# A change to a kernel

A Trainium2 kernel in raw Bass. Each change is traced through the code before it is run; then its result is given, and at the end why.

## The inputs

From the reference program:

~~~python
D_MODEL = 1024
BATCH = 1
SEQ = 256
DEPTH = 1
HEAD_DIM = 128
HEADS_PER_GROUP = 4
ATTN_GROUPS = ((128, 1), (512, 4), (2048, 16))
N_ATTN_GROUPS = len(ATTN_GROUPS)
ATTN_HEADS = HEADS_PER_GROUP * N_ATTN_GROUPS
ATTN_QK_WIDTH = ATTN_HEADS * HEAD_DIM
ATTN_OUT_WIDTH = HEADS_PER_GROUP * HEAD_DIM
BLOCK = 128
ROPE_THETA = 500000.0
ROPE_DIM = HEAD_DIM // 4
SSM_WIDTH = 512
SSM_GROUP = 16
SSM_GROUPS = SSM_WIDTH // SSM_GROUP
SSM_STATE = 64
DT_MIN = 0.001
DT_MAX = 0.1
D_FF = -(-8 * D_MODEL // (3 * 256)) * 256
PLE_DIM = 256
EPS = 1e-6
IN_WIDTH = 3 * ATTN_QK_WIDTH + SSM_WIDTH + 2 * D_MODEL
DEPTH_2 = 2
GRID_W = 64
CTX_LEN = 256
N_MIXERS = 4
Q_BLOCK = 128
ROPE_THETA_2 = 10000.0
NORM_EPS = 1e-6
CONV_WIDTH = 31
CONV_PAD = CONV_WIDTH // 2
GQA_HEADS = 16
GQA_KV_HEADS = 4
GQA_GROUP = GQA_HEADS // GQA_KV_HEADS
GQA_HEAD_DIM = D_MODEL // GQA_HEADS
POOL_WINDOWS = (2, 4, 8, 16)
POOL_GROUP = D_MODEL // len(POOL_WINDOWS)
MLA_HEADS = 16
MLA_NOPE = 64
MLA_V = 64
def setup_inputs(seed=0):
    out = dict(first_inputs(seed))
    for name, value in second_inputs(seed + 1).items():
        if name != "x":
            out[name + "_2"] = value
    return out
def setup_inputs(seed=0):
    import zlib
    import numpy as np
    out = dict(_drawn_inputs(seed))
    spreads = {}
    factors = {'g_mix': 3.822,
     'a_re': 8.0,
     'a_im': 3.353,
     'log_dt': 3.443,
     'b_re': 4.783,
     'b_im': 4.719,
     'c_re': 4.659,
     'c_im': 4.687,
     'ctx_2': 4.027,
     'norm1_g_2': 5.177,
     'conv_b_dw_2': 8.0,
     'conv_ln_g_2': 5.015,
     'conv_ln_b_2': 8.0,
     'gqa_q_norm_2': 8.0,
     'gqa_k_norm_2': 8.0}
    for name, (base, spread) in spreads.items():
        noise = np.random.default_rng([zlib.crc32(name.encode()), seed]).standard_normal(out[name].shape)
        drawn = base * np.exp(spread * noise) if base else spread * noise
        out[name] = __import__('jax').numpy.asarray(drawn.astype(out[name].dtype))
    for name, factor in factors.items():
        out[name] = (out[name] * factor).astype(out[name].dtype)
    return out
~~~

## The kernel

This version passes the check below. Parts that the changes do not touch are left out, as marked.

~~~python
from contextlib import ExitStack
import numpy as np
import concourse.bass as bass
from concourse import mybir
ALU = mybir.AluOpType
ACT = mybir.ActivationFunctionType
F32 = mybir.dt.float32
F32R = mybir.dt.float32r
I32 = mybir.dt.int32
AX_X = mybir.AxisListType.X
P = 128
TR = 8
D = 1024
KD = D // P
T1 = 256
HD = 128
NHG = 4
# ... lines 18 to 47 left out
MODS = 48
# ... lines 49 to 53 left out
def each_block(eng, phase, body, roll=True, first=0):
# ... lines 55 to 70 left out
MOD_ORDER = [0, 1, 2, 4, 5, 3]
MOD_BANK = [6, 6, 6, 6, 4, 2]
TURN_BANK = [7, 7, 7, 7, 5, 7]
# ... lines 74 to 77 left out
def program(nc, I, out):
    ctx = ExitStack()
    with ctx:
        def sb(name, shape, dt=F32):
            return ctx.enter_context(nc.sbuf_tensor(name, shape, dt))
        def sem(name):
            return ctx.enter_context(nc.semaphore(name))
# ... lines 85 to 87 left out
        ahi = sb("ahi", [P, 4096], F32R)
        alo = sb("alo", [P, 4096], F32R)
        X = sb("X", [P, 2, KD, T1])
        cst = sb("cst", [P, CW])
        C = {}
# ... lines 93 to 97 left out
        rstd = sb("rstd", [P, 512])
        sp = sb("sp", [P, 24, 16])
        mods = sb("mods", [P, 2, MODS, 2])
        amul = sb("amul", [P, 8, 2])
# ... lines 102 to 104 left out
        def area(start, n):
            return A[:, start:start + n]
# ... lines 107 to 150 left out
        cacc = area(0, 4096).rearrange("p (c s t) -> p c s t", c=KD, s=2)
        stage = area(4096, 4 * 2 * PADW).rearrange("p (r m s t) -> p r m s t", r=2, m=2, s=2)
        sgc = area(6400, 1024).rearrange("p (r w) -> p r w", r=2)
# ... lines 154 to 160 stand in the diff
        modrow = [rstd[:, :].rearrange("p (r w) -> p r w", r=2), mw1]
# ... lines 162 to 171 left out
        pb = [ctx.enter_context(nc.psum_tensor(f"bank{n}", [P, 512], F32)) for n in range(8)]
# ... lines 173 to 196 left out
        ctx_summed = sem("ctx_summed")
        ctx_std = sem("ctx_std")
        sq_ready = sem("sq_ready")
        sq_used = sem("sq_used")
        std_ready = sem("std_ready")
        rstd_ready = sem("rstd_ready")
        n_ready = sem("n_ready")
        nhi_ready = sem("nhi_ready")
        nlo_ready = sem("nlo_ready")
# ... lines 206 to 254 left out
        u_ready = sem("conv_in_ready")
# ... lines 256 to 262 stand in the diff
        lstd_ready = sem("ln_std_ready")
        lnx_ready = sem("ln_scaled_ready")
        lns_ready = sem("ln_silu_ready")
        lny_ready = sem("ln_silu_product_ready")
        lnhi_ready = sem("ln_hi_ready")
        lnlo_ready = sem("ln_lo_ready")
# ... lines 269 to 321 left out
        def _(sync):
            def load(phase, p):
# ... lines 324 to 327 left out
                sync.dma_start(dst, src).then_inc(landed[p.k], 16)
            def load_mod(layer, t):
                ring_, landed_ = (modraw1, modraw1_landed) if layer else (modraw, modraw_landed)
                n = len(landed_)
                if t >= n:
                    sync.wait_ge(modraw_used, layer * HALVES + t - n + 1)
# ... lines 334 to 336 left out
                sync.dma_start(dst, I["w_mod"][layer][P * c:P * c + P, D * m:D * m + D]).then_inc(landed_[t % n], 16)
            def load_taps(c):
                if c == 0:
                    sync.wait_ge(evac["ple"], 4)
                    sync.wait_ge(sq_used, 3 * 4)
# ... lines 342 to 345 left out
            for name, _ in PHASES:
# ... lines 347 to 358 left out
                if name == "out":
# ... lines 360 to 362 left out
                    sync.dma_start(X[:, 1, :, :], I["ctx"]).then_inc(ctx_landed, 16)
# ... lines 364 to 412 left out
            for u in range(4):
                sync.wait_ge(evac["ff2b"], 2 * (u + 1))
                sync.dma_start(out[:, 2 * u:2 * u + 2, :], X[:, 0, 2 * u:2 * u + 2, :]).then_inc(out_stored, 16)
            sync.wait_ge(out_stored, 64)
        NU = [4, 4, 4, 8, 8, 8, 4]
        NBASE = [sum(NU[:r]) for r in range(8)]
        NSQ = [4, 4, 4, 4, 8, 8, 4]
        SQBASE = [sum(NSQ[:r]) for r in range(8)]
        SQ_AT = [0, 8704, 8704, 14336, 0, 0, 0]
        SUM_BANK = [7, 0, 0, 2, 7, 7, 7]
        NB_AT = [4096, 10752, 10752, 16384, 4096, 4096, 4096]
        def unit(t, r, u):
            return t[:, 0, 2 * u:2 * u + 2, :] if NSQ[r] == 4 else t[:, :, u, :]
        def ring(at, u):
            return area(at + 512 * (u % 4), 512).rearrange("p (a t) -> p a t", a=2)
        def flat(at, u):
            return area(at + 512 * (u % 4), 512)
        def squares(act, r, waits):
            act.activation(stat[:, 40 + r:41 + r], epsb, ACT.Sqrt)
            for u in range(NSQ[r]):
                for s, v in waits(u):
                    act.wait_ge(s, v)
# ... lines 435 to 465 stand in the diff
        epsb = stat[:, 60:61]
        def pw1_bank(l):
            return 2 * (l % 3)
        def half(bank, m):
            return pb[bank][:, 256 * m:256 * m + 256]
# ... lines 471 to 477 left out
        def _(act):
            chain = [0]
            def link(ins):
                chain[0] += 1
                ins.then_inc(ach, 1)
                act.wait_ge(ach, chain[0])
            def hi(p_b, q, k):
# ... lines 485 to 487 left out
                act.activation(whi[:, k % 2, :], raw[:, kk, :], ACT.Copy).then_inc(whi_ready, 1)
# ... lines 489 to 494 left out
            for b in range(2):
# ... lines 496 to 499 left out
                act.activation(whi[:, b, :], raw[:, b, :], ACT.Copy).then_inc(whi_ready, 1)
# ... lines 501 to 503 left out
            act.activation(scc[:, 0:16], C["cc"], ACT.Sigmoid).then_inc(scc_ready, 1)
# ... lines 505 to 533 left out
            def attention_out(n):
                c0 = 2048 + 256 * (n // 2) + 128 * (n % 2)
                act.wait_ge(o_done, n + 1)
                act.activation(ahi[:, c0:c0 + 128], pb[6][:, 0:128], ACT.Copy).then_inc(ohi_ready, 1)
# ... lines 538 to 591 left out
            def after_glu(l):
                p = Pos(FIRST["glu"] + l, l)
                ahead(p)
                if l % 2:
# ... lines 596 to 598 left out
                    for s in range(2):
                        act.activation(glus[:, 512 * s:512 * s + 512], pb[(4 if l == 1 else 0) + s][:, :],
                                       ACT.Sigmoid).then_inc(gsig_ready, 1)
# ... lines 602 to 622 left out
            def act_ffn(p):
                ahead(p)
                if p.least % 2 == 0:
# ... lines 626 to 628 left out
                    act.activation(sg1[:, p.least // 2 % 2, :], pb[p.k][:, :], ACT.Sigmoid).then_inc(sig_ready, 1)
# ... lines 630 to 651 left out
            act.activation(ahi[:, 3584:4096], pin, ACT.Copy).then_inc(phi_ready, 1)
            for u in range(4):
                act.wait_ge(evac["down"], u + 1)
                act.activation(ahi[:, 512 * u:512 * u + 512].rearrange("p (a t) -> p a t", a=2),
                               X[:, 0, 2 * u:2 * u + 2, :], ACT.Copy).then_inc(xhi_ready, 1)
            last_ahead("down")
            ph[0] = "ple"
            for l in range(5):
# ... lines 660 to 662 left out
                if l == 0:
                    for s in range(4):
                        c = act.activation(plep[:, 512 * s:512 * s + 512], pb[s][:, :], ACT.Copy)
                    c.then_inc(plep_ready, 1)
                else:
                    act.activation(area(8704 + 512 * (l - 1), 512), pb[3 + l][:, :], ACT.Sigmoid).then_inc(sig_ready, 1)
                if l == 1:
                    act.wait_ge(ctx_landed, 16)
# ... lines 671 to 685 stand in the diff
                if h >= 2:
                    act.wait_ge(conv_done, 2 * h - 2)
                shift_copies(act, h, 0)
            def convolved(c):
                act.wait_ge(conv_done, c + 1)
                act.activation(cacc[:, c, :, :], pb[4 + c % 2][:, :].rearrange("p (s t) -> p s t", s=2), ACT.Identity,
                               bias=C["convb"][:, c:c + 1]).then_inc(conv_out, 1)
            def act_pw1(p):
# ... lines 694 to 697 left out
                if p.least % 2:
                    act.wait_ge(block_done, p.b + 1)
                    for m in range(2):
# ... lines 701 to 703 left out
                        act.activation(sgc[:, m, :], pb[pw1_bank(p.least) + m][:, :], ACT.Sigmoid).then_inc(sig_ready, 1)
# ... lines 705 to 712 left out
            for u in range(KD):
                act.wait_ge(cen_ready, u + 1)
                if u >= 4:
                    act.wait_ge(vsum_done, u - 3)
# ... lines 717 to 735 stand in the diff
            def relus(p):
# ... lines 737 to 739 left out
                for m in range(1 if one else 2):
                    if one:
                        n, w = p.l, 32 + p.l
                        par, src = (p.least % 2), pb[p.k]
                        first = p.least < 2
                    else:
                        n, w = p.l * 2 + m, p.l * 2 + m
                        par, src = m, pb[2 * p.k + m]
                        first = p.least < 1
                    if not first:
                        act.wait_ge(hid_sq, w - 1)
                    act.activation(rl[:, par, :], src[:, :], ACT.Relu).then_inc(relu_ready, 1)
# ... lines 752 to 758 stand in the diff
                    if p.least == COUNT[name] - 1:
# ... lines 760 to 778 left out
            down2("ff2a", 0, 1024, 0)
# ... lines 780 to 786 stand in the diff
                n = UNITS[e]
                act.activation(gsq[:, 512 * n:512 * n + 512], area(512 * n, 512), ACT.Square).then_inc(gq_sq, 1)
            def head_std(e):
                n = UNITS[e]
                act.wait_ge(gq_ms, e + 1)
                act.activation(gsq[:, 512 * n:512 * n + 512], pb[MS_BANK[e]][:, :], ACT.Sqrt, scale=1.0 / 64,
                               bias=epsb).then_inc(gq_std, 1)
# ... lines 794 to 816 left out
            def gexp(i):
                for b in range(2):
# ... lines 819 to 821 left out
                    act.activation(pg[:, i % 2, b, :], pb[2 * (i % 2) + b][:, :], ACT.Exp,
                                   bias=stat[:, 16 + 2 * (i % 2) + b:17 + 2 * (i % 2) + b], scale=0.125,
# ... lines 824 to 831 left out
            def gout(c):
                act.wait_ge(o_done, TR + 2 * c + 2)
                act.activation(ahi[:, 256 * c:256 * c + 256], pb[6 + c % 2][:, 0:256], ACT.Copy).then_inc(ohi_ready, 1)
# ... lines 835 to 842 left out
            each_block(act, "wo", but_last("wo"))
# ... lines 844 to 850 stand in the diff
        def _(dve):
            chain = [0]
            def link(ins):
                chain[0] += 1
                ins.then_inc(dch, 1)
                dve.wait_ge(dch, chain[0])
            def lo(p_b, k):
                dve.wait_ge(whi_ready, p_b + 3)
                dve.tensor_tensor(wlo[:, k % 2, :], raw[:, (k + 2) % 4, :], whi[:, k % 2, :].bitcast(F32),
                                  ALU.subtract).then_inc(wlo_ready, 1)
# ... lines 861 to 874 left out
            def exact_exp(dst, a, k, r, bits):
# ... lines 876 to 884 left out
                for c in (1 / 120, 1 / 24, 1 / 6, 0.5, 1.0, 1.0):
                    link(dve.tensor_tensor(dst, dst, r, ALU.mult))
                    link(dve.tensor_scalar(dst, dst, c, None, ALU.add))
                link(dve.tensor_tensor(dst, dst, bits, ALU.mult))
# ... lines 889 to 892 left out
            exact_exp(dt_, C["ldt"], sp[:, 2, :], sp[:, 3, :], sp[:, 4, :])
            link(dve.tensor_tensor(th, C["li"], dt_, ALU.mult))
# ... lines 895 to 913 stand in the diff
                dve.wait_ge(whi_ready, b + 1)
                dve.tensor_tensor(wlo[:, b, :], raw[:, b, :], whi[:, b, :].bitcast(F32), ALU.subtract)\
                   .then_inc(wlo_ready, 1)
            dve.wait_ge(scc_ready, 1)
            dve.tensor_tensor(scc[:, 0:16], scc[:, 0:16], C["cc"], ALU.mult).then_inc(silu_ready, 1)
# ... lines 919 to 947 left out
            dve.wait_ge(nlo_ready, 4)
# ... lines 949 to 980 left out
            def rotate(n):
# ... lines 982 to 991 left out
                dve.tensor_tensor(part, part, rotb, ALU.add).then_inc(roped, 1)
# ... lines 993 to 1067 left out
            def mix_lo(j):
                dve.wait_ge(mixhi_ready, j + 1)
                dve.tensor_tensor(alo[:, 512 * j:512 * j + 512], mix[:, 512 * j:512 * j + 512],
                                  ahi[:, 512 * j:512 * j + 512].bitcast(F32), ALU.subtract).then_inc(mixlo_ready, 1)
            for l in range(2):
# ... lines 1073 to 1076 left out
                for s in range(2):
# ... lines 1078 to 1080 left out
                    dve.tensor_tensor(m, m, glut[:, 512 * n:512 * n + 512], ALU.add).then_inc(mix_ready, 1)
# ... lines 1082 to 1127 left out
            for u in range(4):
                dve.wait_ge(xhi_ready, u + 1)
                dve.tensor_tensor(alo[:, 512 * u:512 * u + 512].rearrange("p (a t) -> p a t", a=2),
                                  X[:, 0, 2 * u:2 * u + 2, :],
                                  ahi[:, 512 * u:512 * u + 512].bitcast(F32).rearrange("p (a t) -> p a t", a=2),
                                  ALU.subtract).then_inc(xlo_ready, 1)
            last_ahead("down")
            ph[0] = "ple"
            for l in range(5):
                p = Pos(FIRST["ple"] + l, l)
                if l:
# ... lines 1139 to 1141 left out
                    dve.wait_ge(plep_ready, 1)
                    link(dve.tensor_tensor(s, s, plep[:, 512 * u:512 * u + 512], ALU.mult))
# ... lines 1144 to 1149 stand in the diff
                gb = g.unsqueeze(2).broadcast_to([P, 8, 2])
                link(dve.scalar_tensor_tensor(amul[:, :, :], sc, 1.0, gb, ALU.add, ALU.mult))
# ... lines 1152 to 1179 stand in the diff
                if p.least % 2:
# ... lines 1181 to 1185 left out
                    for m in range(2):
                        c = p.l - 1 + m
                        dve.wait_ge(sig_ready, 15 + c + 1)
                        dve.tensor_tensor(stage[:, h % 2, m, :, 15:15 + T1],
                                          sgc[:, m, :].rearrange("p (s t) -> p s t", s=2),
                                          pb[pw1_bank(p.least - 1) + m][:, :].rearrange("p (s t) -> p s t", s=2),
                                          ALU.mult).then_inc(u_ready, 1)
# ... lines 1193 to 1217 stand in the diff
                                                ALU.mult, ALU.add)
# ... lines 1219 to 1248 left out
            def head_norm(e):
                n = UNITS[e]
                x, rs = area(512 * n, 512), gsq[:, 512 * n:512 * n + 512]
# ... lines 1252 to 1254 left out
                dve.scalar_tensor_tensor(x, x, g, rs, ALU.mult, ALU.mult).then_inc(gq_n, 1)
            def head_rotate(e):
# ... lines 1257 to 1272 left out
                dve.tensor_tensor(part, a, b, ALU.add).then_inc(gq_ready, 1)
# ... lines 1274 to 1296 left out
            def glo(c):
                dve.wait_ge(ohi_ready, TR + c + 1)
                dve.tensor_tensor(alo[:, 256 * c:256 * c + 256], pb[6 + c % 2][:, 0:256],
                                  ahi[:, 256 * c:256 * c + 256].bitcast(F32), ALU.subtract).then_inc(olo_ready, 1)
# ... lines 1301 to 1329 left out
        def _(pool):
            chain = [0]
            def link(ins):
                chain[0] += 1
                ins.then_inc(pch, 1)
# ... lines 1335 to 1341 stand in the diff
            for n in range(1, 8):
# ... lines 1343 to 1346 left out
                pool.tensor_tensor(powers[:, n, 0, :], a, b, ALU.subtract)
# ... lines 1348 to 1368 left out
            def turn_forward(j):
# ... lines 1370 to 1377 left out
                pool.tensor_tensor(h_s[:, j % 2, 1, :], q1[:, 1, :], q2[:, 0, :], ALU.add).then_inc(h_ready, 1)
# ... lines 1379 to 1386 left out
            for c in range(4):
                pool.wait_ge(yhi_ready, c + 1)
                pool.tensor_tensor(alo[:, 3072 + 256 * c:3328 + 256 * c], u_s[:, c, :],
                                   ahi[:, 3072 + 256 * c:3328 + 256 * c].bitcast(F32), ALU.subtract)\
                    .then_inc(ylo_ready, 1)
            for n in range(8):
# ... lines 1393 to 1399 stand in the diff
                    pool.wait_ge(hhi_ready, n + l + 1)
                    pool.tensor_tensor(alo[:, at + w * s:at + w * s + w], h[:, w * l:w * l + w],
                                       ahi[:, at + w * s:at + w * s + w].bitcast(F32), ALU.subtract)\
# ... lines 1403 to 1405 left out
            pool.tensor_tensor(alo[:, 3584:4096], pin, ahi[:, 3584:4096].bitcast(F32), ALU.subtract)\
                .then_inc(plo_ready, 1)
            pool.wait_ge(evac["ple"], 4)
            for r in range(2):
# ... lines 1410 to 1421 stand in the diff
                        pool.wait_ge(relu_ready, 2 * i + (n + m + 1))
                        pool.tensor_tensor(hid[:, bass.ds(1024 * i + 512 * m, 512)], rl[:, m, :], rl[:, m, :],
                                           ALU.mult).then_inc(hid_sq, 1)
            squares_of(0, 0, 30)
# ... lines 1426 to 1432 stand in the diff
                pool.wait_ge(whi_ready, b + 3)
# ... lines 1434 to 1440 stand in the diff
            hidden_lo(27, 2, 16, 512, hid, 2048)
        @block.tensor
        def _(pe):
            def three(out_, w_hi, w_lo, a_hi, a_lo, start, stop, **kw):
                pe.matmul(out_, w_hi, a_hi, start=start, stop=False, **kw)
                pe.matmul(out_, w_hi, a_lo, start=False, stop=False, **kw)
                return pe.matmul(out_, w_lo, a_hi, start=False, stop=stop, **kw)
            def tiles(p, kn):
                w = BLK // kn
                return (t[:, p.k % 2, :].rearrange("p (c m) -> p c m", c=kn) for t in (whi, wlo)), w
            def feature_block(p, kn, outs, at, t, chunk_wait=None, free=False):
# ... lines 1452 to 1454 left out
                for c, m in ([(c, m) for c in range(kn) for m in ms] if (chunk_wait or free) and t == 512 else
# ... lines 1456 to 1458 left out
                    mm = three(outs(m), wh[:, c, P * m:P * m + P], wl[:, c, P * m:P * m + P],
                               ahi[:, at + t * c:at + t * c + t], alo[:, at + t * c:at + t * c + t],
                               c == 0, c == kn - 1)
                    if free and m == ms[-1] and c in (1, 3):
                        mm.then_inc(chunks_free, 1)
                mm.then_inc(block_done, 1)
            def token_block(p, t, na):
                pe.wait_ge(wlo_ready, p.b + 1)
                (wh, wl), _ = tiles(p, KD)
                for a in range(na):
                    for c in range(KD):
                        x0 = t * c + P * a
                        bank = pb[(p.l % 2 if na == 2 else 2 + a // 2)]
                        mm = three(bank[:, 256 * (a % 2):256 * (a % 2) + 256], ahi[:, x0:x0 + P], alo[:, x0:x0 + P],
                                   wh[:, c, :], wl[:, c, :], c == 0, c == KD - 1)
                mm.then_inc(block_done, 1)
            def row_block(p, at, t, last, bank0=0, tile_wait=None):
# ... lines 1476 to 1479 left out
                for c, m in ([(c, m) for m in range(8) for c in range(2)] if last else
# ... lines 1481 to 1484 left out
                    mm = three(o_, wh[:, c, P * m:P * m + P], wl[:, c, P * m:P * m + P],
# ... lines 1486 to 1488 left out
                    if last and c == 1 and m % per == per - 1 and m < 7:
                        mm.then_inc(bank_done, 1)
                mm.then_inc(block_done, 1)
            def mod_piece(layer, t):
# ... lines 1493 to 1497 left out
                if c == 0 and m >= 1:
                    pe.wait_ge(modrow_ready, 6 * layer + m)
                pe.wait_ge(landed_[k], 16 * (r + 1))
                for n in range(4):
                    mm = pe.matmul(sums_[32 * n:32 * n + 32, :], scc[:, 2 * c:2 * c + 32],
                                   w[:, 256 * n:256 * n + 256], start=(c == 0), stop=(c == KD - 1))
                mm.then_inc(modraw_used, 1)
            def mod_turn(layer, m):
                pe.wait_ge(modrow_ready, 6 * layer + m + 1)
                pick = C["ident"].rearrange("p (g w) -> p g w", g=4)[:, :, 0:2]
                for n in range(2):
                    x0 = 256 + 16 * (MOD_ORDER[m] if layer else m) + 8 * n
                    mm = pe.matmul(pb[TURN_BANK[m] if layer else 7][:, x0:x0 + 8], modrow[layer][:, m % 2, P * n:P * n + P], pick,
                                   start=True, stop=True)
# ... lines 1512 to 1517 stand in the diff
                    pe.wait_ge(ssm_landed, 32)
# ... lines 1519 to 1521 left out
                for s in range(2):
                    mm = pe.matmul(half(2 + 2 * (j % 2), s), bl[r:r + 32, j // 4, s, :], u_s[r:r + 32, j // 4, :],
                                   start=True, stop=True)
                mm.then_inc(bu_done, 1)
            def ssm_y(j):
# ... lines 1527 to 1532 left out
                for s in range(2):
                    mm = pe.matmul(pb[6][r:r + 32, 256 * (c % 2):256 * (c % 2) + 256], ct[:, s, j, :],
                                   h_s[:, j % 2, s, :], start=(s == 0), stop=(s == 1))
                mm.then_inc(y_done, 1)
# ... lines 1537 to 1543 left out
            def scores(n):
# ... lines 1545 to 1549 left out
                for kt in range(1 + qt):
                    for g in range(NG):
                        mm = pe.matmul(pb[4 + kt][:, P * g:P * g + P], q_s[:, NHG * g + h, P * qt:P * qt + P],
                                       k_s[:, NHG * g + h, P * kt:P * kt + P], start=True, stop=True)
                mm.then_inc(s_done, 1)
            def turn_probs(n):
# ... lines 1556 to 1558 left out
                for kt in range(1 + n % 2):
                    for g in range(NG):
                        x0 = 384 * kt + P * g
                        mm = pe.transpose(pb[2 + kt][:, P * g:P * g + P], pr[:, n % 2, x0:x0 + P], C["ident"])
                mm.then_inc(pt_done, 1)
            def weigh(n):
# ... lines 1565 to 1576 left out
                mm.then_inc(o_done, 1)
# ... lines 1578 to 1610 left out
            for l in range(4):
# ... lines 1612 to 1620 left out
                feature_block(Pos(FIRST["glu"] + l, l), 4, lambda m: half(b0 + m // 2, m % 2), 3072, T1)
# ... lines 1622 to 1624 left out
            for l in range(2):
                feature_block(Pos(FIRST["attnproj"] + l, l), 4, lambda m: half(4 + 2 * l + m // 2, m % 2), 2048, T1)
            for l in range(4):
# ... lines 1628 to 1633 stand in the diff
                feature_block(p, KD, lambda m: half(p.k, m), 0, T1,
                              (lambda c: wait_norm(pe, 1, c)) if p.least == 0 else None)
            each_block(pe, "ffn", pe_ffn)
            for l in range(11):
                pe.wait_ge(hlo_ready, l + 1)
                row_block(Pos(FIRST["down"] + l, l), 2048, T1, l == 10, 4)
            pe.wait_ge(plo_ready, 1)
            for l in range(5):
                p = Pos(FIRST["ple"] + l, l)
                if l == 0:
                    feature_block(p, 2, lambda m: half(m // 2, m % 2), 3584, T1)
                else:
                    feature_block(p, KD, lambda m: half(3 + l, m), 0, T1,
                                  (lambda c: pe.wait_ge(xlo_ready, c // 2 + 1)) if l == 1 else None)
                if l == 2:
# ... lines 1649 to 1662 stand in the diff
                if l >= 3:
# ... lines 1664 to 1668 left out
            def convolve(c):
# ... lines 1670 to 1677 left out
                for g in range(TAP_GROUPS):
                    for q in range(4):
                        mm = pe.matmul(pb[4 + c % 2][32 * q:32 * q + 32, :], taps[:, c % 4, g, q, :],
                                       shifted[:, r, q, m, :, 4 * g:4 * g + T1], start=(g == 0),
                                       stop=(g == TAP_GROUPS - 1))
                mm.then_inc(conv_done, 1)
# ... lines 1684 to 1708 left out
            channel_sum(7).then_inc(msum_done, 1)
# ... lines 1710 to 1717 stand in the diff
                if l == 1:
# ... lines 1719 to 1721 left out
                feature_block(p, KD, lambda m: pb[2 * p.k + m][:, :], 0, 512,
                              (lambda c: pe.wait_ge(lnlo_ready, c + 1)) if l == 0 else None)
            pe.wait_ge(evac["pw2"], 6)
# ... lines 1725 to 1730 stand in the diff
                    pe.wait_ge(relu_ready, 32 + p.l - 3 if one else 2 * p.l - 6)
                feature_block(p, KD, (lambda m: half(p.k, m)) if one else (lambda m: pb[2 * p.k + m][:, :]), 0,
                              T1 if one else 512, (lambda c: wait_norm(pe, r, c)) if p.least == 0 else None,
# ... lines 1734 to 1745 left out
            each_block(pe, "ff2a", lambda p: pe_ff2(p, "ff2a", 11, 0, 512))
            pe.wait_ge(evac["ff2a"], 3)
# ... lines 1748 to 1753 stand in the diff
                pe.wait_ge(gq_sq, e + 1)
                if e >= 4:
                    pe.wait_ge(gq_std, e - 1)
                pe.matmul(pb[MS_BANK[e]][:, :], C["halves"], gsq[:, 512 * n:512 * n + 512], start=True, stop=True)\
# ... lines 1758 to 1766 left out
            for l in range(7):
# ... lines 1768 to 1776 left out
                elif l < 6:
                    pe.wait_ge(wlo_ready, p.b + 1)
                    (wh, wl), _ = tiles(p, KD)
                    for m in range(2):
                        for c in range(KD):
                            mm = three(half(2 + l, m), wh[:, c, P * m:P * m + P], wl[:, c, P * m:P * m + P],
                                       ahi[:, 512 * c:512 * c + 256], alo[:, 512 * c:512 * c + 256],
                                       c == 0, c == KD - 1)
                    mm.then_inc(block_done, 1)
# ... lines 1786 to 1791 left out
            def gscores(i):
# ... lines 1793 to 1799 left out
                for b in range(2):
                    rows_ = slice(64 * b, 64 * b + 64)
                    mm = pe.matmul(pb[2 * (i % 2) + b][:, :], qg[rows_, c, P * qt:P * qt + P], kg[rows_, c // 4, :],
                                   start=True, stop=True)
                mm.then_inc(s_done, 1)
            def gturn(i):
# ... lines 1806 to 1808 left out
                for b in range(2):
                    for kt in range(4):
                        x0 = 256 * (kt % 2) + P * b
                        mm = pe.transpose(pb[4 + kt // 2][:, x0:x0 + P], pg[:, i % 2, b, P * kt:P * kt + P],
                                          C["ident"])
                mm.then_inc(pt_done, 1)
            def gweigh(i):
# ... lines 1816 to 1819 left out
                for kt in range(4):
                    for b in range(2):
                        kh = 2 * (c // 4) + b
                        mm = pe.matmul(pb[6 + c % 2][64 * b:64 * b + 64, P * qt:P * qt + P],
# ... lines 1824 to 1826 left out
                mm.then_inc(o_done, 1)
# ... lines 1828 to 1839 left out
            pe.wait_ge(olo_ready, TR + 8)
# ... lines 1841 to 1846 stand in the diff
    return np.asarray(v).reshape(n, P).T
# ... lines 1848 to 1868 left out
    return dict(ident=np.eye(P, dtype=f), ones=np.ones((P, P), f), halves=halves, rotg=rot, invf=invf), \
# ... lines 1870 to 1934 left out
~~~

## The check

Each version is built for the chip and then run in the instruction-level simulator with its race detector on. The run must end, and the outputs must be finite and agree with the reference within bounds. A version can fail by a data race, a semaphore race, a deadlock, NaN or inf, wrong values, a read of memory that it has not written, or a refusal by the build. The simulator fills memory that was never written with NaN and refuses most reads of bytes that still belong to an earlier tile.

## Change 1, to the kernel above

~~~diff
--- before.py
+++ after.py
@@ -154,7 +154,6 @@
         taps = area(7424, 4096).rearrange("p (r g q w) -> p r g q w", r=4, g=TAP_GROUPS, q=4)
         shifted = area(11520, 2 * 16 * SHIFTW).rearrange("p (r q m s t) -> p r q m s t", r=2, q=4, m=2, s=2)
         csq = area(11520, 2048).rearrange("p (r w) -> p r w", r=4)
-        mean_s = area(13568, 512)
         assert 11520 + 2 * 16 * SHIFTW <= 20608
         mr1 = sb("modraw1", [P, 3, 1024])
         mw1 = sb("modrow1", [P, 2, 256])
@@ -256,7 +255,12 @@
         conv_done = sem("conv_chunk_done")
         conv_out = sem("conv_out")
         msum_done = sem("mean_done")
-        mean_ready = sem("mean_ready")
+        spread_done = sem("rstd_spread")
+        ctx_rstd = sem("ctx_rstd_ready")
+        ctx_spread = sem("ctx_rstd_spread")
+        shifted_ready = sem("norm_shifted")
+        lrstd_ready = sem("ln_rstd_ready")
+        lspread_done = sem("ln_rstd_spread")
         cen_ready = sem("centred_ready")
         vsq_ready = sem("var_sq_ready")
         vsum_done = sem("var_sum_done")
@@ -435,31 +439,53 @@
                 if u >= 4:
                     act.wait_ge(sq_used, SQBASE[r] + u - 3)
                 act.activation(ring(SQ_AT[r], u), unit(X, r, u), ACT.Square).then_inc(sq_ready, 1)
-        def sum_pair(pe, bank, s, u):
-            pe.matmul(bank, C["ones"], s[:, 0:256], start=(u == 0), stop=False)
-            return pe.matmul(bank, C["ones"], s[:, 256:512], start=False, stop=(u == 3))
+        QW = [64, 64, 64, 64, 128, 128, 64]
+        def quad_sums(pe, out_, s, w, first, last):
+            tiles = 128 // w
+            for a in range(tiles):
+                for q in range(4):
+                    x0 = 4 * w * a + w * q
+                    mm = pe.matmul(out_[32 * q:32 * q + 32, :], C["ones"][:, 0:32], s[:, x0:x0 + w],
+                                   start=(first and a == 0), stop=(last and a == tiles - 1))
+            return mm
         def sums(pe, r):
+            w = QW[r]
             for u in range(NSQ[r]):
                 pe.wait_ge(sq_ready, SQBASE[r] + u + 1)
-                s = flat(SQ_AT[r], u)
-                if NSQ[r] == 4:
-                    mm = sum_pair(pe, pb[SUM_BANK[r]][:, 0:256], s, u)
-                else:
-                    mm = pe.matmul(pb[SUM_BANK[r]][:, :], C["ones"], s, start=(u == 0), stop=(u == 7))
-                mm.then_inc(sq_used, 1)
+                quad_sums(pe, pb[SUM_BANK[r]][:, 0:w], flat(SQ_AT[r], u), w, u == 0, u == NSQ[r] - 1)\
+                    .then_inc(sq_used, 1)
         def std(act, r):
-            w = 256 if NSQ[r] == 4 else 512
+            w = QW[r]
             act.wait_ge(sq_used, SQBASE[r + 1])
             act.activation(rstd[:, 0:w], pb[SUM_BANK[r]][:, 0:w], ACT.Sqrt, scale=1.0 / D, bias=epsb).then_inc(std_ready, 1)
+        def spread_quads(pe, out_, quads, w):
+            for q in range(4):
+                mm = pe.matmul(out_[:, w * q:w * q + w], C["ident"][:, 32 * q:32 * q + 1].broadcast_to([P, P]), quads,
+                               start=True, stop=True)
+            return mm
+        def spread(pe, r):
+            w = QW[r]
+            pe.wait_ge(rstd_ready, r + 1)
+            spread_quads(pe, pb[SUM_BANK[r]][:, 0:4 * w], rstd[:, 0:w], w).then_inc(spread_done, 1)
         def hi_parts(act, r):
             for u in range(NU[r]):
                 act.wait_ge(n_ready, NBASE[r] + u + 1)
                 act.activation(ahi[:, 512 * u:512 * u + 512], flat(NB_AT[r], u), ACT.Copy).then_inc(nhi_ready, 1)
-        def lo_parts(pool, r):
+        def lo_part(eng, r, u):
+            eng.wait_ge(nhi_ready, NBASE[r] - 4 * (r > 2) + u + 1)
+            eng.tensor_tensor(alo[:, 512 * u:512 * u + 512], flat(NB_AT[r], u),
+                              ahi[:, 512 * u:512 * u + 512].bitcast(F32), ALU.subtract).then_inc(nlo_ready, 1)
+        def modulated(act, r, layer, shift):
             for u in range(NU[r]):
-                pool.wait_ge(nhi_ready, NBASE[r] - 4 * (r > 2) + u + 1)
-                pool.tensor_tensor(alo[:, 512 * u:512 * u + 512], flat(NB_AT[r], u),
-                                   ahi[:, 512 * u:512 * u + 512].bitcast(F32), ALU.subtract).then_inc(nlo_ready, 1)
+                nb = ring(NB_AT[r], u)
+                act.wait_ge(n_ready, NBASE[r] + u + 1)
+                for a in range(2):
+                    c, t = (u, a) if NU[r] == 8 else (2 * u + a, 0)
+                    i = act.activation(nb[:, a, :], nb[:, a, :], ACT.Identity, scale=amul[:, c, t:t + 1],
+                                       bias=mods[:, layer, 8 * shift + c, t:t + 1])
+                i.then_inc(shifted_ready, 1)
+                act.wait_ge(shifted_ready, NBASE[r] - NBASE[3] + u + 1)
+                act.activation(ahi[:, 512 * u:512 * u + 512], flat(NB_AT[r], u), ACT.Copy).then_inc(nhi_ready, 1)
         def wait_norm(pe, r, kc=None):
             n = NU[r] if kc is None else (kc // 2 + 1 if NU[r] == 4 else kc + 1)
             pe.wait_ge(nlo_ready, NBASE[r] - 4 * (r > 2) + n)
@@ -671,15 +697,15 @@
                     for u in range(4):
                         act.activation(ring(SQ_AT[3], u), X[:, 1, 2 * u:2 * u + 2, :], ACT.Square)\
                            .then_inc(ctx_squares, 1)
+            act.wait_ge(ctx_summed, 4)
+            act.activation(rstd[:, 256:320], pb[1][:, 256:320], ACT.Sqrt, scale=1.0 / D, bias=epsb)\
+               .then_inc(ctx_std, 1)
             squares(act, 2, lambda u: [(evac["ple"], u + 1)])
             std(act, 2)
             last_ahead("ple")
-            act.wait_ge(ctx_summed, 4)
-            act.activation(rstd[:, 256:512], pb[1][:, 256:512], ACT.Sqrt, scale=1.0 / D, bias=epsb)\
-               .then_inc(ctx_std, 1)
             squares(act, 3, lambda u: [(n_ready, NBASE[2] + u + 1)])
             std(act, 3)
-            hi_parts(act, 3)
+            modulated(act, 3, 0, 0)
             ph[0] = "pw1"
             def copies(h):
                 act.wait_ge(u_ready, 2 * h + 2)
@@ -717,19 +743,22 @@
                 act.activation(csq[:, u % 4, :], cacc[:, u, :, :].rearrange("p s t -> p (s t)"), ACT.Square)\
                    .then_inc(vsq_ready, 1)
             act.wait_ge(vsum_done, KD)
-            act.activation(rstd[:, :], pb[1][:, :], ACT.Sqrt, scale=1.0 / D, bias=epsb).then_inc(lstd_ready, 1)
-            for u in range(KD):
-                act.wait_ge(lnx_ready, u + 1)
-                act.activation(csq[:, u % 4, :], cacc[:, u, :, :].rearrange("p s t -> p (s t)"), ACT.Sigmoid)\
-                   .then_inc(lns_ready, 1)
+            act.activation(rstd[:, 0:128], pb[2][:, 0:128], ACT.Sqrt, scale=1.0 / D, bias=epsb).then_inc(lstd_ready, 1)
+            for u in range(KD + 1):
+                if u < KD:
+                    cu = cacc[:, u, :, :].rearrange("p s t -> p (s t)")
+                    act.wait_ge(lnx_ready, u + 1)
+                    if u >= 4:
+                        act.wait_ge(lny_ready, u - 3)
+                    act.activation(csq[:, u % 4, :], cu, ACT.Sigmoid, scale=C["lng"][:, u:u + 1],
+                                   bias=C["lnb"][:, u:u + 1])
+                    act.activation(cu, cu, ACT.Identity, scale=C["lng"][:, u:u + 1], bias=C["lnb"][:, u:u + 1])\
+                       .then_inc(lns_ready, 1)
                 if u >= 1:
                     v = u - 1
                     act.wait_ge(lny_ready, v + 1)
                     act.activation(ahi[:, 512 * v:512 * v + 512], cacc[:, v, :, :].rearrange("p s t -> p (s t)"),
                                    ACT.Copy).then_inc(lnhi_ready, 1)
-            act.wait_ge(lny_ready, KD)
-            act.activation(ahi[:, 512 * 7:4096], cacc[:, 7, :, :].rearrange("p s t -> p (s t)"),
-                           ACT.Copy).then_inc(lnhi_ready, 1)
             mod_rows(1, 3)
             ph[0] = "pw2"
             each_block(act, "pw2", but_last("pw2"))
@@ -752,7 +781,7 @@
             squares(act, 4, lambda u: [(evac["pw2"], u + 1)])
             std(act, 4)
             last_ahead("pw2")
-            hi_parts(act, 4)
+            modulated(act, 4, 0, 3)
             mod_rows(1, 4)
             def up2(name, hbase, w, u_at):
                 def body(p):
@@ -780,7 +809,7 @@
             squares(act, 5, lambda u: [(evac["ff2a"], u + 1)])
             std(act, 5)
             last_ahead("ff2a")
-            hi_parts(act, 5)
+            modulated(act, 5, 1, 0)
             mod_rows(1, 5)
             def head_squares(e, l):
                 act.wait_ge(evac["qkv"], l + 1)
@@ -844,7 +873,7 @@
             squares(act, 6, lambda u: [(evac["wo"], u + 1)])
             std(act, 6)
             last_ahead("wo")
-            hi_parts(act, 6)
+            modulated(act, 6, 1, 3)
             up2("ff1b", 32, 512, 2048)
             down2("ff2b", 32, 512, 2048)
         @block.vector
@@ -895,19 +924,23 @@
             reduce_angle(th, sp[:, 2, :], sp[:, 7, :])
             dve.tensor_copy(sp[:, 2, :], sp[:, 7, :]).then_inc(sin_in, 1)
             def reciprocal_std(r):
-                w = 256 if NSQ[r] == 4 else 512
+                w = QW[r]
                 dve.wait_ge(std_ready, r + 1)
-                link(dve.reciprocal(rstd[:, 0:w], rstd[:, 0:w]))
+                dve.reciprocal(rstd[:, 0:w], rstd[:, 0:w]).then_inc(rstd_ready, 1)
+                dve.wait_ge(spread_done, r + 1)
             def norm_gain(r, g):
                 reciprocal_std(r)
-                for u in range(4):
-                    nb = ring(NB_AT[r], u)
-                    for a in range(2):
-                        c = 2 * u + a
-                        dst = X[:, 0, c, :] if r == 2 else nb[:, a, :]
-                        i = dve.scalar_tensor_tensor(dst, X[:, 0, c, :], g[:, c:c + 1], rstd[:, 0:256],
-                                                     ALU.mult, ALU.mult)
-                    i.then_inc(n_ready, 1)
+                for u in range(5):
+                    if u < 4:
+                        nb = ring(NB_AT[r], u)
+                        for a in range(2):
+                            c = 2 * u + a
+                            dst = X[:, 0, c, :] if r == 2 else nb[:, a, :]
+                            i = dve.scalar_tensor_tensor(dst, X[:, 0, c, :], g[:, c:c + 1], pb[SUM_BANK[r]][:, 0:256],
+                                                         ALU.mult, ALU.mult)
+                        i.then_inc(n_ready, 1)
+                    if u >= 1 and r == 1:
+                        lo_part(dve, r, u - 1)
             dve.wait_ge(x_landed, 16)
             norm_gain(0, C["gmix"])
             for b in range(2):
@@ -1144,6 +1177,8 @@
                     xu = X[:, 0, 2 * u:2 * u + 2, :]
                     dve.tensor_tensor(xu, xu, s.rearrange("p (a t) -> p a t", a=2), ALU.add).then_inc(evac["ple"], 1)
                 but_last("ple")(p)
+            dve.wait_ge(ctx_std, 1)
+            dve.reciprocal(rstd[:, 256:320], rstd[:, 256:320]).then_inc(ctx_rstd, 1)
             norm_gain(2, C["gfinal"])
             def modulate_amul(layer, s, g):
                 sc = mods[:, layer, 8 * s:8 * s + 8, :]
@@ -1152,28 +1187,24 @@
             def norm_mod(r, layer, shift, g):
                 modulate_amul(layer, shift + 1, g)
                 reciprocal_std(r)
-                rs = rstd[:, :].rearrange("p (s t) -> p s t", s=2)
-                nb0 = NBASE[r] - 4 * (r > 2)
-                for u in range(NU[r]):
-                    nb = ring(NB_AT[r], u)
-                    if u >= 4:
-                        dve.wait_ge(nlo_ready, nb0 + u - 3)
-                    if NU[r] == 8:
-                        link(dve.tensor_tensor(nb, X[:, :, u, :], rs, ALU.mult))
-                        for s in range(2):
-                            i = dve.tensor_scalar(nb[:, s, :], nb[:, s, :], amul[:, u, s:s + 1],
-                                                  mods[:, layer, 8 * shift + u, s:s + 1], ALU.mult, ALU.add)
-                    else:
-                        link(dve.tensor_tensor(nb, X[:, 0, 2 * u:2 * u + 2, :],
-                                               rstd[:, 0:256].unsqueeze(1).broadcast_to([P, 2, T1]), ALU.mult))
-                        for a in range(2):
-                            c = 2 * u + a
-                            i = dve.tensor_scalar(nb[:, a, :], nb[:, a, :], amul[:, c, 0:1],
-                                                  mods[:, layer, 8 * shift + c, 0:1], ALU.mult, ALU.add)
-                    i.then_inc(n_ready, 1)
+                rs = pb[SUM_BANK[r]]
+                if r == 3:
+                    dve.wait_ge(ctx_spread, 1)
+                for u in range(NU[r] + 1):
+                    if u < NU[r]:
+                        nb = ring(NB_AT[r], u)
+                        if u >= 4:
+                            dve.wait_ge(nlo_ready, NBASE[r] - 4 + u - 3)
+                        if NU[r] == 8:
+                            i = dve.tensor_tensor(nb, X[:, :, u, :], rs[:, :].rearrange("p (s t) -> p s t", s=2),
+                                                  ALU.mult)
+                        else:
+                            i = dve.tensor_tensor(nb, X[:, 0, 2 * u:2 * u + 2, :],
+                                                  rs[:, 0:256].unsqueeze(1).broadcast_to([P, 2, T1]), ALU.mult)
+                        i.then_inc(n_ready, 1)
+                    if u >= 1:
+                        lo_part(dve, r, u - 1)
             last_ahead("ple")
-            dve.wait_ge(ctx_std, 1)
-            link(dve.reciprocal(rstd[:, 256:512], rstd[:, 256:512]))
             norm_mod(3, 0, 0, C["g1"][:, 0:8])
             ph[0] = "pw1"
             def dve_pw1(p):
@@ -1193,25 +1224,26 @@
                 ahead(p)
             each_block(dve, "pw1", dve_pw1, roll=False)
             dve.wait_ge(msum_done, 1)
-            link(dve.tensor_scalar(mean_s, pb[0][:, :], 1.0 / D, None, ALU.mult))
             for u in range(KD):
                 cu = cacc[:, u, :, :].rearrange("p s t -> p (s t)")
-                dve.tensor_tensor(cu, cu, mean_s, ALU.subtract).then_inc(cen_ready, 1)
+                dve.scalar_tensor_tensor(cu, pb[0][:, :], -1.0 / D, cu, ALU.mult, ALU.add).then_inc(cen_ready, 1)
             dve.wait_ge(lstd_ready, 1)
-            link(dve.reciprocal(rstd[:, :], rstd[:, :]))
-            for u in range(KD):
-                cu = cacc[:, u, :, :].rearrange("p s t -> p (s t)")
-                link(dve.tensor_tensor(cu, cu, rstd[:, :], ALU.mult))
-                dve.tensor_scalar(cu, cu, C["lng"][:, u:u + 1], C["lnb"][:, u:u + 1], ALU.mult, ALU.add)\
-                   .then_inc(lnx_ready, 1)
-                if u >= 1:
+            dve.reciprocal(rstd[:, 0:128], rstd[:, 0:128]).then_inc(lrstd_ready, 1)
+            dve.wait_ge(lspread_done, 1)
+            for u in range(KD + 2):
+                if u < KD:
+                    cu = cacc[:, u, :, :].rearrange("p s t -> p (s t)")
+                    dve.tensor_tensor(cu, cu, pb[2][:, :], ALU.mult).then_inc(lnx_ready, 1)
+                if 1 <= u <= KD:
                     v = u - 1
                     cv = cacc[:, v, :, :].rearrange("p s t -> p (s t)")
                     dve.wait_ge(lns_ready, v + 1)
                     dve.tensor_tensor(cv, cv, csq[:, v % 4, :], ALU.mult).then_inc(lny_ready, 1)
-            cv = cacc[:, 7, :, :].rearrange("p s t -> p (s t)")
-            dve.wait_ge(lns_ready, 8)
-            dve.tensor_tensor(cv, cv, csq[:, 3, :], ALU.mult).then_inc(lny_ready, 1)
+                if u >= 2:
+                    v = u - 2
+                    dve.wait_ge(lnhi_ready, v + 1)
+                    dve.tensor_tensor(alo[:, 512 * v:512 * v + 512], cacc[:, v, :, :].rearrange("p s t -> p (s t)"),
+                                      ahi[:, 512 * v:512 * v + 512].bitcast(F32), ALU.subtract).then_inc(lnlo_ready, 1)
             def gated_add(layer, gate, c, s, src):
                 xs = X[:, s, c, :]
                 return dve.scalar_tensor_tensor(xs, src, mods[:, layer, 8 * gate + c, s:s + 1], xs,
@@ -1335,7 +1367,8 @@
                 pool.wait_ge(pch, chain[0])
             pool.memset(tab[:, :, 0, :, 0:1], 1.0)
             link(pool.memset(tab[:, :, 1, :, 0:1], 0.0))
-            lo_parts(pool, 0)
+            for u in range(4):
+                lo_part(pool, 0, u)
             pool.wait_ge(sin_out, 2)
             link(pool.tensor_copy(powers[:, 0, 0, :], sp[:, 9, :]))
             link(pool.tensor_copy(powers[:, 0, 1, :], sp[:, 8, :]))
@@ -1393,7 +1426,6 @@
                 pool.wait_ge(evac["in"], GATE0 + n + 1)
                 g = gates[:, 2 * n:2 * n + 2, :]
                 pool.tensor_scalar(g, g, 0.5, 0.5, ALU.mult, ALU.add).then_inc(gate_ready, 1)
-            lo_parts(pool, 1)
             def hidden_lo(n, first, end, w, h, at):
                 for l in range(first, end):
                     s = l % 4
@@ -1410,12 +1442,6 @@
                 pool.memset(stage[:, r, :, :, 0:15], 0.0)
                 i = pool.memset(stage[:, r, :, :, 15 + T1:PADW], 0.0)
             i.then_inc(pad_ready, 1)
-            lo_parts(pool, 3)
-            for u in range(KD):
-                pool.wait_ge(lnhi_ready, u + 1)
-                pool.tensor_tensor(alo[:, 512 * u:512 * u + 512], cacc[:, u, :, :].rearrange("p s t -> p (s t)"),
-                                   ahi[:, 512 * u:512 * u + 512].bitcast(F32), ALU.subtract).then_inc(lnlo_ready, 1)
-            lo_parts(pool, 4)
             def squares_of(n, first, end):
                 with pool.Fori(first // 2, end // 2) as i:
                     for m in range(2):
@@ -1426,7 +1452,6 @@
             hidden_lo(11, 0, 2, 1024, hid, 0)
             squares_of(0, 30, 32)
             hidden_lo(11, 2, 16, 1024, hid, 0)
-            lo_parts(pool, 5)
             for l in range(6):
                 b = FIRST["qkv"] + l
                 k = b % 4
@@ -1434,7 +1459,6 @@
                 pool.wait_ge(wlo_ready, b + 2)
                 pool.tensor_tensor(wlo[:, k % 2, :], raw[:, (k + 2) % 4, :], whi[:, k % 2, :].bitcast(F32),
                                    ALU.subtract).then_inc(wlo_ready, 1)
-            lo_parts(pool, 6)
             squares_of(32, 0, 14)
             hidden_lo(27, 0, 2, 512, hid, 2048)
             squares_of(32, 14, 16)
@@ -1512,6 +1536,7 @@
                 mm.then_inc(mod_turned, 1)
             pe.wait_ge(cst_landed, 16)
             sums(pe, 0)
+            spread(pe, 0)
             def ssm_bu(j):
                 r = 32 * (j % 4)
                 if j == 0:
@@ -1628,6 +1653,7 @@
                 feature_block(Pos(FIRST["out"] + l, l), KD, lambda m: half(4 + l, m), 0, T1,
                               (lambda c: pe.wait_ge(mixlo_ready, c // 2 + 1)) if l == 0 else None)
             sums(pe, 1)
+            spread(pe, 1)
             def pe_ffn(p):
                 if p.least >= 4:
                     pe.wait_ge(evac["ffn"], 2 * p.h - 2)
@@ -1649,14 +1675,17 @@
                     pe.wait_ge(plep_ready, 1)
                     for u in range(4):
                         pe.wait_ge(ctx_squares, u + 1)
-                        sum_pair(pe, pb[1][:, 256:512], flat(SQ_AT[3], u), u).then_inc(ctx_summed, 1)
+                        quad_sums(pe, pb[1][:, 256:320], flat(SQ_AT[3], u), 64, u == 0, u == 3).then_inc(ctx_summed, 1)
             sums(pe, 2)
+            spread(pe, 2)
             def mod_pieces(first, n):
                 for t in range(first, first + n):
                     mod_piece(1, t)
             mod_pieces(0, 4)
-            pe.wait_ge(std_ready, 3)
             sums(pe, 3)
+            pe.wait_ge(ctx_rstd, 1)
+            spread_quads(pe, pb[2][:, 256:512], rstd[:, 256:320], 64).then_inc(ctx_spread, 1)
+            spread(pe, 3)
             mod_pieces(4, 4)
             def pw1_block(l):
                 p = Pos(FIRST["pw1"] + l, l)
@@ -1710,8 +1739,9 @@
             mod_pieces(28, 2)
             for u in range(KD):
                 pe.wait_ge(vsq_ready, u + 1)
-                pe.matmul(pb[1][:, :], C["ones"], csq[:, u % 4, :], start=(u == 0), stop=(u == KD - 1))\
-                  .then_inc(vsum_done, 1)
+                quad_sums(pe, pb[2][:, 0:128], csq[:, u % 4, :], 128, u == 0, u == KD - 1).then_inc(vsum_done, 1)
+            pe.wait_ge(lrstd_ready, 1)
+            spread_quads(pe, pb[2][:, :], rstd[:, 0:128], 128).then_inc(lspread_done, 1)
             mod_pieces(30, 2)
             for l in range(4):
                 p = Pos(FIRST["pw2"] + l, l)
@@ -1725,6 +1755,7 @@
             mod_pieces(32, 4)
             pe.wait_ge(evac["pw2"], 8)
             sums(pe, 4)
+            spread(pe, 4)
             mod_pieces(36, 4)
             def pe_ff1(p, one, r):
                 if p.least >= 4:
@@ -1748,6 +1779,7 @@
             mod_pieces(40, 4)
             pe.wait_ge(evac["ff2a"], 8)
             sums(pe, 5)
+            spread(pe, 5)
             mod_pieces(44, 4)
             def head_sums(e):
                 n = UNITS[e]
@@ -1841,6 +1873,7 @@
             for l in range(4):
                 feature_block(Pos(FIRST["wo"] + l, l), KD, lambda m: half(l, m), 0, T1)
             sums(pe, 6)
+            spread(pe, 6)
             each_block(pe, "ff1b", lambda p: pe_ff1(p, True, 6))
             each_block(pe, "ff2b", lambda p: pe_ff2(p, "ff2b", 27, 2048, 256))
 def chunked(v, n=KD):
~~~

### Trace

**Step 1. The diff in order.**
- `mean_s` is dropped. Semaphores `spread_done`, `ctx_rstd`, `ctx_spread`, `shifted_ready`, `lrstd_ready` and `lspread_done` are added, and `mean_ready` is removed.
- `quad_sums`/`sums`/`std` put token quarter q on partitions 32q..32q+31, `QW[r]` columns wide. `spread_quads` and `spread` broadcast it back over `SUM_BANK[r]`. `lo_part` takes an engine. `modulated` moves scale and shift to ACT.
- ACT: the ctx Sqrt is narrowed to `pb[1][:, 256:320]` and moved before `squares(act, 2, ...)`. Calls to `modulated` replace `hi_parts` for r = 3..6. The LN loop takes gain and bias on ACT, and the LN Sqrt ahead of it reads `pb[2]`.
- DVE: reciprocals are narrow, norms read PSUM, low parts move in from Pool, the ctx reciprocal moves earlier, and the LN loop changes.
- Pool: `lo_parts` for r = 1, 3..6 and the LN low parts are removed.
- PE: `spread` follows every `sums`. The ctx sums are quads. `pe.wait_ge(std_ready, 3)` goes, and a ctx spread into `pb[2][:, 256:512]` appears. LN variance moves to `pb[2]`.

**Step 2. Are the quad sums the right numbers?** For w = 64, tiles = 2 and x0 = 256a + 64q, so chunk a, tokens 64q..64q+63. For w = 128, x0 = 128q over 512 columns. `start` is set at u = 0, a = 0 once per q. The Trainium skill's PSUM page makes a first matmul clear bits over the bank times the written quadrants, so each q clears only its own quadrant. Accumulation closes with `last and a == tiles - 1`.

**Step 3. Does the spread return them?** The stationary operand `C["ident"][:, 32 * q:32 * q + 1].broadcast_to([P, P])` holds 1 only in row 32q, so every output row receives `quads[32q, :]` in columns wq..wq+w. `rstd[:, 0:w]` is written on all 128 partitions by `std`, so zero never multiplies an unwritten NaN.

**Step 4. Order inside one bank for an ordinary r.** PE sums increment `sq_used`. ACT reads in `std` and increments `std_ready`. DVE inverts and increments `rstd_ready`. PE's `spread` waits `rstd_ready, r + 1`, writes, and increments `spread_done`. DVE waits that and reads. For r = 0, 1, 2, 4, 5, 6 each handover of the bank has a wait.

**Step 5. Could PE reuse the bank while DVE still reads it?** A phase's first block waits per chunk; chunk 7 needs the last `nlo_ready`, which follows the last norm read, so only that first block's bank matters. For pw1 it is `pw1_bank(0)` = 0, with 1, against bank 2 for r = 3. For ffn it is `half(p.k, m)`. By block counts 28 + 4 + 2 + 4 its start is 38, giving bank 2 if `p.k` is the block number mod 4; the definition of `Pos` is left out. `MOD_BANK` entries running beside norms are 6, 4 and 2 against `SUM_BANK` 0/2, 7 and 7. `mod_turn(1, 5)` uses bank 7, but ACT issues `mod_rows(1, 5)` after `modulated` has seen all of r = 5's `n_ready`. No clash appears in printed lines.

**Step 6. `modulated` counts.** NBASE = 0, 4, 8, 12, 20, 28, 36, 40. `shifted_ready` runs 1..8, 9..16, 17..24, 25..28, matching `NBASE[r] - NBASE[3] + u + 1`. `amul` is written under `link`, which waits for completion before any `n_ready`. It is rewritten for the next r only after DVE's own low parts waited for the previous `nhi_ready`, which follows ACT's reads.

**Step 7. Does DVE block itself on the nb ring?** At u = 4 it waits for one low part of this r; trips 1, 2 and 3 issued low parts 0, 1 and 2. At u = 7 it needs four, and six were issued. The low part of u - 1 needs ACT's `nhi_ready` for u - 1, which needs only `n_ready` of u - 1. There is no cycle. Two engines increment `nlo_ready`, but Pool's four are awaited by `dve.wait_ge(nlo_ready, 4)` before DVE adds any.

**Step 8. LN loop.** DVE trip u gives lnx u, waits `lns_ready` u, then `lnhi_ready` u - 1. ACT trip u - 1 supplies lns u before its own wait on `lny_ready` u - 1, which DVE trip u - 1 gave. Trip 0 needs nothing; DVE's last trip, u = 9, waits lnhi 8 from ACT's u = 8. `csq` reuse has `act.wait_ge(lny_ready, u - 3)`. Each VectorE instruction has one PSUM tensor: `pb[0]` with `cu`, or `pb[2]` with `cu`. `pb[2]` is next written by the second pw2 block at the earliest if pw2 starts at bank 0, after `lnlo_ready` 8.

**Step 9. The ctx part before r = 3.** ACT waits `ctx_summed, 4`, reads `pb[1][:, 256:320]` and increments `ctx_std`. DVE inverts and increments `ctx_rstd` before `norm_gain(2, ...)`. PE produces `ctx_summed` at l == 2, without needing this ACT read, so nothing deadlocks. ACT's later squares into the ring at 14336 follow the same wait.

**Step 10. The ctx spread and `std(act, 3)`, both on bank 2.** The PE lines are `sums(pe, 3)`, `pe.wait_ge(ctx_rstd, 1)`, `spread_quads(pe, pb[2][:, 256:512], ...)`, then `spread(pe, 3)`. `SUM_BANK[3]` is 2. The last sum brings `sq_used` to SQBASE[4] = 16. ACT's `std(act, 3)` waits exactly `sq_used` 16 and reads `pb[2][:, 0:64]` on 128 partitions.

What holds PE back until that read is over? Only `ctx_rstd`, and DVE raised it before `norm_gain(2)`, whose `n_ready` feeds `squares(act, 3, ...)`. The wait is therefore already met when the sums finish. The wait on `rstd_ready` 4, which would order PE behind ACT's read, sits inside `spread(pe, 3)`, after the ctx spread. The removed wait on `std_ready` 3 concerned r = 2 and would not help.

So four matmuls write columns 256..511 of bank 2 in all four quadrants while ACT reads columns 0..63. The columns are disjoint, but the PSUM page reports a collision for a TensorE write against a ScalarE read on one bank and quadrant even at disjoint columns, and asks for guards by bank.

**Step 11. Removed Pool work.** Later Pool loops keep their own waits, `relu_ready`, `hhi_ready`, `whi_ready` and `wlo_ready`; nothing printed leaned on the departed low parts.

**Step 12. Weighing.** Sums, spreads, counts and loops hold on paper. The unordered pair in step 10 exists on every schedule, since no semaphore joins ACT's r = 3 Sqrt read to the ctx spread, and both start from the same matmul's completion. The forecast is a PSUM bank conflict on bank 2. The remaining doubt is whether the detector reports accesses to disjoint columns, and the left-out `Pos`.

Verdict before the run: it fails with a data race (chance of passing: 17 in 100).

### Result

The version failed with a data race.

~~~text
PsumBankConflict: PSUM bank conflict (core 0): Activation READ(bank2) and the earlier PE WRITE(bank2) both use PSUM bank 2, partitions 0-31, and nothing orders them: the earlier instruction is PE instruction #4228 and engine Activation is only synchronized with PE instructions through #4224.
Prior Instruction I-8982 :  PE Matmult out=[dt.float32@bank2_set+448:[[512, 128], [1, 64]]] in=[dt.float32@rstd_set+256:[[512, 128], [1, 64]], dt.float32@cst_set+96:[[759, 128], [0, 128]]] start_tensor_calc=True stop_tensor_calc=True tile_size=(128, 128) tile_position=(0, 0)  update:S[ctx_rstd_spread]++1
Current Instruction I-1337 : ACT Activation wait:S[sq_used]>=16 out=[dt.float32@rstd_set:[[512, 128], [1, 64]]] in=[dt.float32@bank2_set:[[512, 128], [1, 64]], dt.float32@stat_set+60:[[64, 128], [1, 1]], 0.0009765625, 0] func=ActivationFunctionType.Sqrt  update:S[std_ready]++1
~~~

## Trying a fix

Step 10 found this fault. PE #4228, updating `ctx_rstd_spread`, is the ctx spread's last matmul, into bank 2 at +448; ACT's Sqrt over columns 0..63 waits only `sq_used` 16. Running `spread(pe, 3)` first supplies the order through its wait on `rstd_ready` 4, which follows `std_ready`.

~~~diff
--- before.py
+++ after.py
@@ -1684,7 +1684,7 @@
             mod_pieces(0, 4)
             sums(pe, 3)
+            spread(pe, 3)
             pe.wait_ge(ctx_rstd, 1)
             spread_quads(pe, pb[2][:, 256:512], rstd[:, 256:320], 64).then_inc(ctx_spread, 1)
-            spread(pe, 3)
             mod_pieces(4, 4)
             def pw1_block(l):
~~~

PE now writes bank 2 only after DVE's reciprocal, hence after ACT's read. DVE's norm for r = 3 waits `spread_done` 4 and then `ctx_spread` 1 before its first bank 2 read, so the later ctx matmuls meet no reader. No count changes and no cycle appears. The two spreads fill disjoint columns with single closed groups. The remaining doubt is the later phases, which the failed run never reached, and their left-out bank choices. Chance of passing: 77 in 100.

The patched version passed the check.

The pass confirms that the order on bank 2 was the missing thing, and that none of the later phases, which the failed run had not reached, fails this check. Of PE's writes to bank 2 in r = 3, only the two spreads wait for DVE's reciprocal; the sums still come before ACT's read. The patched version was not run on a chip. It cures the fault: only the start of the ctx spread beside ACT's Sqrt and DVE's reciprocal is given up. A wait on `std_ready` 4 ahead of the ctx spread would be another place.

## Why change 1 failed

The deciding rule is from the Trainium skill's PSUM page: engines are to be kept apart by bank and quadrant, even at disjoint columns. Before the change no PE write to bank 2 followed the last r = 3 sum ahead of ACT's read: the ctx sums stayed in bank 1, and DVE read their inverse from `rstd`.

On a chip the same unordered pair can raise `PSUM_COLLISION` and spoil ACT's read; whether the two short accesses overlap there was not run.

The trace in hindsight. Step 10 decided it: the right bank, columns, wait value and stale gate.

Two slips, neither decisive. Step 8, "DVE trip u gives lnx u": the other figures there are counts, and trip u raises `lnx_ready` to u + 1. Step 12, "both start from the same matmul's completion": only ACT waits for it, through `sq_used` 16; the ctx spread waits on `ctx_rstd`, already met, and merely follows in PE's queue.

The result settles one doubt of step 12: the detector does report disjoint columns of one bank. Step 5's starting bank for ffn rests on the left-out `Pos` and block counts, and step 8's on an assumed pw2 start; the patched version raised nothing there.

To carry over. When a PE write is added to a PSUM bank after the matmul whose semaphore releases another engine's read of that bank, check that a wait holds it until that read ends, or that it is issued before the releasing matmul; disjoint columns do not help, disjoint 32-partition quadrants do. The same holds for any two engines that access one bank and quadrant, for reads as for writes.
